# A change to a kernel

A Trainium2 kernel in Tile. Each change is traced through the code before it is run; then its result is given, and at the end why.

## The inputs

From the reference program:

~~~python
D_MODEL = 1024
BATCH = 1
SEQ = 512
DEPTH = 1
A_HEADS = 8
A_DK = 128
A_DV = D_MODEL // A_HEADS
A_QK = A_HEADS * A_DK
A_V = A_HEADS * A_DV
B_HEADS = 4
B_DK = (D_MODEL // 2) // B_HEADS
B_DV = D_MODEL // B_HEADS
B_QK = B_HEADS * B_DK
B_V = B_HEADS * B_DV
GLA_RANK = 16
GLA_TAU = 16.0
CHUNK = 64
N_EXPERTS = 32
TOP_K = 4
D_FF = D_MODEL
SWIGLU_LIMIT = 7.0
SWIGLU_ALPHA = 1.702
MOE_BLOCK = 128
PLE_DIM = 256
LN_EPS = 1e-5
RMS_EPS = 1e-6
DN_ALPHA = (2.0 * DEPTH) ** 0.25
DN_BETA = (8.0 * DEPTH) ** -0.25
IN_SIZES = (A_QK, A_QK, A_V, A_V, B_QK, B_QK, B_V, B_V, GLA_RANK, D_MODEL, D_MODEL)
D_IN = sum(IN_SIZES)
kernel_name = 'hybrid_hgrn2_gla_moe_block'
_first_inputs = setup_inputs
_narrow_inputs = setup_inputs
~~~

The reference program's inputs, by name, type and shape:

~~~text
x: float32 [1, 512, 1024]
p: float32 [1, 1, 512, 256]
emb_ln_g: float32 [1024]
emb_ln_b: float32 [1024]
hgrn_lb: float32 [2, 1024]
w_in: float32 [1, 1024, 9232]
w_gla_up: float32 [1, 16, 512]
b_gla_up: float32 [1, 512]
norm_a_g: float32 [1, 128]
norm_b_g: float32 [1, 256]
w_proj_a: float32 [1, 1024, 1024]
w_proj_b: float32 [1, 1024, 1024]
w_out: float32 [1, 1024, 1024]
ln_mix_g: float32 [1, 1024]
ln_mix_b: float32 [1, 1024]
w_router: float32 [1, 1024, 32]
b_router: float32 [1, 32]
w_gate_up: float32 [1, 32, 1024, 2048]
b_gate_up: float32 [1, 32, 2048]
w_down: float32 [1, 32, 1024, 1024]
b_down: float32 [1, 32, 1024]
w_ple_gate: float32 [1, 1024, 1024]
w_ple_proj: float32 [1, 256, 1024]
ln_moe_g: float32 [1, 1024]
ln_moe_b: float32 [1, 1024]
~~~

## The kernel

This version passes the check below. Parts that the changes do not touch are left out, as marked.

~~~python
import math
from contextlib import ExitStack, nullcontext
import concourse.bass as bass
import concourse.tile as tile
from concourse import mybir
from concourse._compat import with_exitstack
from concourse.masks import make_identity
F32 = mybir.dt.float32
F32R = mybir.dt.float32r
BF16 = mybir.dt.bfloat16
I32 = mybir.dt.int32
U32 = mybir.dt.uint32
# ... lines 13 to 16 left out
PSUM = bass.MemoryType.PSUM
DRAM = bass.MemoryType.DRAM
P = 128
S = 512
NT = S // P
D = 1024
KD = D // P
NE = 32
TOPK = 4
DFF = 1024
LIMIT = 7.0
SW_ALPHA = 1.702
LN_EPS = 1e-5
RMS_EPS = 1e-6
ALPHA = 2.0 ** 0.25
QSCALE = 128.0 ** -0.5
OFF_QA, OFF_FA, OFF_IA, OFF_GA = 0, 1024, 2048, 3072
OFF_QB, OFF_KB, OFF_VB, OFF_RB = 4096, 4608, 5120, 6144
# ... lines 35 to 43 stand in the diff
RING3 = 2
# ... lines 45 to 54 stand in the diff
FETCH_AT = 3
AFTER = 2
# ... lines 57 to 70 stand in the diff
    v_, s_, g_, t_ = nc.vector, nc.scalar, nc.gpsimd, nc.tensor
    def col(vec, n):
        return vec.rearrange("(n p) -> p n", p=P)
    def rowb(vec):
        return vec.rearrange("(o d) -> o d", o=1).to_broadcast([P, vec.shape[0]])
    x = a["x"][0]
    w_in = a["w_in"][0]
    dram = ctx.enter_context(tc.tile_pool(name="dram", bufs=1, space=DRAM))
# ... lines 79 to 83 left out
    h2_d = dram.tile([S, D], F32, name="h2_d")
    y_d = dram.tile([S + P, D], F32, name="y_d")
    b_d = dram.tile([3 * NE, 3 * D], BF16, name="b_d")
    const = ctx.enter_context(tc.tile_pool(name="const", bufs=1, side="left"))
    split = ctx.enter_context(tc.tile_pool(name="split", bufs=3, side="left"))
    ring = ctx.enter_context(tc.tile_pool(name="ring", bufs=3, side="left"))
    vg_pool = ctx.enter_context(tc.tile_pool(name="vg", bufs=3, side="left"))
    hT = ctx.enter_context(tc.tile_pool(name="hT", bufs=4, side="left"))
    psm = ctx.enter_context(tc.tile_pool(name="psm", bufs=4, space=PSUM))
# ... lines 93 to 96 left out
    sp = start.enter_context(tc.tile_pool(name="start", bufs=2, side="right"))
# ... lines 98 to 100 left out
        xt = sp.tile([P, D], F32, name="xt", tag="xt", bufs=4)
# ... lines 102 to 110 left out
            raw = ring.tile([P, 4, 512], F32, name="raw", tag="raw")
# ... lines 112 to 116 left out
    ident = const.tile([P, P], F32, name="ident")
    make_identity(nc, ident)
    mhalf = const.tile([P, NT], F32, name="mhalf")
    v_.memset(mhalf, -0.5)
    ones_f = const.tile([P, P], F32, name="ones_f")
    v_.memset(ones_f, 1.0)
    def broadcast_row(dst, row):
        for i in range(2):
            pt = psm.tile([P, 512], F32, name="pbr", tag="att")
            t_.matmul(pt, ones_f[0:1, :], row[:, i * 512:(i + 1) * 512], start=True, stop=True)
            s_.activation(dst[:, i * 512:(i + 1) * 512], pt, AF.Copy)
    ahead = [SPLIT_AHEAD]
# ... lines 129 to 136 stand in the diff
        return hi, lo
    def mm3(items):
        for ps, (xh, xl), (wh, wl), start, stop, keep in items:
            for x, st in ((xl, start), (xh, False)):
                t_.matmul(ps, wh if keep else x, x if keep else wh, start=st, stop=False)
        for ps, (xh, xl), (wh, wl), start, stop, keep in items:
            t_.matmul(ps, wl if keep else xh, xh if keep else wl, start=False, stop=stop)
    def project(ps_pool, wap, ncols, act, mode, evac, raws=(), tiles=range(NT)):
        blocks = range(ncols // P) if mode == "T" else tiles
# ... lines 146 to 148 left out
        ps = [ps_pool.tile([P, 512], F32, name="proj", tag="proj", bufs=4) for _ in blocks]
# ... lines 150 to 153 left out
                raw = ring.tile([P, kper, ncols], F32, name="raw", tag="raw")
# ... lines 155 to 171 left out
    def row_stats(pool, src, m=P, keep=lambda ins: ins, bufs=1):
        st = pool.tile([m, 2, 6], F32, name="ln_st", tag="ln_st")
        for i in range(2):
            keep(v_.bn_stats(st[:, i, :], src[:, i * 512:(i + 1) * 512]))
        mv = pool.tile([m, 2], F32, name="ln_mv", tag="ln_mv", bufs=bufs)
        keep(v_.bn_aggr(mv, st))
        rs = pool.tile([m, 1], F32, name="ln_rs", tag="ln_rs", bufs=bufs)
        keep(v_.tensor_scalar(rs, mv[:, 1:2], LN_EPS, None, op0=ALU.add))
        g_.tensor_tensor(rs, rs, mhalf[:m, 0:1], op=ALU.pow)
        return mv[:, 0:1], rs
    def normed(dst, src, stats, gb, bb, keep=lambda ins: ins):
        mean, rs = stats
        keep(v_.scalar_tensor_tensor(dst, src, mean, gb, op0=ALU.subtract, op1=ALU.mult))
        keep(v_.scalar_tensor_tensor(dst, dst, rs, bb, op0=ALU.mult, op1=ALU.add))
    def layer_norm(pool, dst, src, gb, bb, m=P):
# ... lines 187 to 193 left out
        for half in range(2):
            pt = psm.tile([P, 4, P], F32, name="pt", tag="att")
# ... lines 196 to 207 left out
    att = ExitStack()
    ap_ = att.enter_context(tc.tile_pool(name="attn", bufs=2, side="right"))
# ... lines 210 to 216 left out
    g_.affine_select(cmask_f, ones_f, pattern=[[1, P]], base=0, channel_multiplier=-1,
                     compare_op=ALU.is_ge, fill=0.0)
# ... lines 219 to 260 left out
        first, last = bs[:, :, 0], bs[:, :, sub - 1]
        r2 = ap_.tile([P, ns], F32, name="r2", tag="r2")
        v_.tensor_tensor(r2, first, last, op=ALU.add)
# ... lines 264 to 268 left out
        s_.activation(qt, en, AF.Exp, scale=gs)
        s_.activation(en, en, AF.Exp, scale=-gs)
        v_.tensor_tensor(qt, qt, q, op=ALU.mult)
        v_.scalar_tensor_tensor(en, k, kmul, en, op0=ALU.mult, op1=ALU.mult)
# ... lines 273 to 303 left out
        for lv, half in enumerate((0, 1, 2, 4, 8, 16, 32, 64)):
# ... lines 305 to 383 left out
                po = psm.tile([P, 512], F32, name="po", tag="att")
# ... lines 385 to 404 left out
                pt = psm.tile([P, 512], F32, name="pt", tag="att")
# ... lines 406 to 439 left out
        bs, ks, qs, vg = {}, {}, {}, {}
# ... lines 441 to 458 left out
        st = {}
# ... lines 460 to 499 left out
        v_.tensor_reduce(fm, flags, axis=AX.X, op=ALU.max)
        v_.tensor_scalar(fm, fm, 1.0, None, op0=ALU.is_gt)
# ... lines 502 to 506 left out
    def join_a(oT):
        for c in range(2):
            gate = (gate_b, gt)[c]
            nc.sync.dma_start(gate, ga_d[4 * c:4 * c + 4].rearrange("i p t -> p i t"))
            def ev(i, ps):
                v_.tensor_tensor(gate[:, i, :], ps, gate[:, i, :], op=ALU.mult)
                if i % 2:
                    g_.dma_start(m1_d[4 * c + i - 1:4 * c + i + 1].rearrange("i p t -> p i t"), gate[:, i - 1:i + 1, :])
            project(psm, a["w_proj_a"][0][:, c * 512:(c + 1) * 512], 512, lambda k: oT[k], "T", ev)
# ... lines 516 to 523 stand in the diff
        v_.tensor_tensor(lrl[:, :, :16], lrw, f32(lrh[:, :, :16]), op=ALU.subtract)
        pl = psm.tile([P, 512], F32, name="pl", tag="proj", bufs=4)
        for k in range(KD):
            xh, xl = h_act(k)
            mm3([(pl, (xh, xl), (lrh[:, k, :], lrl[:, k, :]), k == 0, k == KD - 1, True)])
# ... lines 529 to 532 left out
        bs, ks, qs, vg = {}, {}, {}, {}
        for h in range(4):
            pg = psm.tile([P, 512], F32, name="pg", tag="att")
# ... lines 536 to 559 left out
        st = {}
# ... lines 561 to 610 left out
    last = part_a(None, oTa)
# ... lines 612 to 619 left out
        for u, dst in enumerate((vt, gt)):
# ... lines 621 to 623 left out
    with tc.If(wide[0] > 0):
        with tc.tile_pool(name="rob", bufs=1, side="right") as rp:
# ... lines 626 to 648 left out
    rtc = ctx.enter_context(tc.tile_pool(name="rtc", bufs=1, side="right"))
    ep = ctx.enter_context(tc.tile_pool(name="ep", bufs=1, side="right"))
    h2x = ExitStack()
    h2p = h2x.enter_context(tc.tile_pool(name="h2p", bufs=1, side="right"))
    K4 = NT * TOPK
    brt = rtc.tile([1, NE], F32, name="brt")
    wrw = h2p.tile([P, KD, NE], F32, name="wrw")
    iota_e = rtc.tile([P, NE], F32, name="iota_e")
    iota_s = rtc.tile([P, P], F32, name="iota_s")
    pcol = rtc.tile([P, 1], F32, name="pcol")
# ... lines 659 to 667 stand in the diff
    tixf = rtc.tile([P, NT, TOPK], F32, name="tixf")
    mask = rtc.tile([P, NT, NE], F32, name="mask")
    mask_b = rtc.tile([P, NT, NE], BF16, name="mask_b")
# ... lines 671 to 683 stand in the diff
        nc.gpsimd.dma_start(wrw, a["w_router"][0].rearrange("(k p) e -> p k e", p=P))
        nc.gpsimd.dma_start(brt, a["b_router"][0].rearrange("(o e) -> o e", o=1))
        g_.iota(iota_e, pattern=[[1, NE]], base=0, channel_multiplier=0, allow_small_or_imprecise_dtypes=True)
# ... lines 687 to 710 stand in the diff
            for n in range(NT):
                t_.matmul(pv[:, e, :], ohs[:, n, e, :], ids[:, n, :], start=(n == 0), stop=(n == NT - 1))
        tb = pool.tile([P, ne, 3], F32, name="tb", tag="tb")
# ... lines 714 to 729 stand in the diff
        v_.tensor_tensor(ws, ws, tw[:, :, 2], op=ALU.add)
    def tables(pool, e0, ne, base, gi, si, ws, places):
# ... lines 732 to 739 stand in the diff
    s_.activation(sig_cap, sig_cap, AF.Sigmoid, scale=SW_ALPHA)
    brows = ep.tile([P, 3 * D], BF16, name="brows")
    bhl, bdl = brows[:, :2 * DFF], brows[:, 2 * DFF:]
    sel = ep.tile([P, NE], BF16, name="sel")
    v_.memset(sel, 0.0)
# ... lines 745 to 750 left out
    gb2 = h2p.tile([P, 2, D], F32, name="gb2")
# ... lines 752 to 763 left out
    for c in range(2):
        def ev(i, ps):
# ... lines 766 to 768 left out
            hi = H1[c][:, i, :]
# ... lines 770 to 776 left out
    nc.gpsimd.dma_start(gb2[:, 1, :], rowb(a["ln_mix_b"][0]))
# ... lines 778 to 780 left out
    h2t = plx.enter_context(tc.tile_pool(name="h2t", bufs=1, side="left"))
    plp = plx.enter_context(tc.tile_pool(name="plp", bufs=1, side="left"))
# ... lines 783 to 797 stand in the diff
    ohs_f = ep.tile([P, K4 * NE + NT * M], F32, name="ohs_f", tag="xg")
    oh = ohs_f[:, :K4 * NE].rearrange("p (k e) -> p k e", e=NE)
    ohf = ohs_f[:, K4 * NE:].rearrange("p (n m) -> p n m", m=M)
# ... lines 801 to 804 left out
    ohs0 = rtc.tile([P, NT, 4, P], BF16, name="ohs", tag="ohs")
    lg = psm.tile([P, 4, P], F32, name="plg", tag="att")[:, :, :NE]
    ppv = psm.tile([P, 4, P], F32, name="ppos", tag="att")[:, :, :NE]
# ... lines 808 to 810 left out
        for half in range(2):
            pt = psm.tile([P, 4, P], F32, name="pt", tag="att")
# ... lines 813 to 841 left out
    def place(n, halves=(0, 1)):
# ... lines 843 to 850 left out
    def embed(i):
        n = i % NT
        cs = slice(i // NT * P, (i // NT + 1) * P)
        if n == 0:
            raw = emb["gate"] = plp.tile([P, KD, P], F32, name="rawg", tag="rawg")
            nc.scalar.dma_start(raw, a["w_ple_gate"][0][:, cs].rearrange("(k q) c -> q k c", q=P))
            rawp = emb["proj"] = plp.tile([P, 2, P], F32, name="rawp")
            nc.scalar.dma_start(rawp, a["w_ple_proj"][0][:, cs].rearrange("(k q) c -> q k c", q=P))
            emb["out"] = plp.tile([P, NT, P], F32, name="stg")
        t = slice(n * P, (n + 1) * P)
        pg = psm.tile([P, 512], F32, name="ple", tag="att")
        for k in range(KD):
            t_.matmul(pg[:, :P], H2[:, k, t], emb["gate"][:, k, :], start=(k == 0), stop=(k == KD - 1))
        for k in range(2):
            t_.matmul(pg[:, P:2 * P], pT[:, k, t], emb["proj"][:, k, :], start=(k == 0), stop=(k == 1))
        dst = emb["out"][:, n, :]
        s_.activation(dst, pg[:, :P], AF.Sigmoid)
        v_.tensor_tensor(dst, pg[:, P:2 * P], dst, op=ALU.mult)
        if n == NT - 1:
            nc.gpsimd.dma_start(y_d[:S, cs].rearrange("(n q) c -> q n c", q=P), emb["out"], accum_op=ALU.add)
# ... lines 871 to 873 left out
        items = []
# ... lines 875 to 882 left out
        return {n: psm.tile([P, 512], F32, name="proj", tag="proj", bufs=4) for n in tiles}
    def add_out(c, ps):
        cs = slice(c * 512, (c + 1) * 512)
# ... lines 886 to 888 left out
        held, ps = [], out_banks((0, 1))
# ... lines 890 to 894 left out
        pt = psm.tile([P, 512], F32, name="pt", tag="att")
# ... lines 896 to 901 left out
    ps = out_banks((2, 3))
# ... lines 903 to 908 left out
    ps = out_banks((2, 3))
    held = []
    for m in range(4):
        held.append(out_parts(0, m))
        if m == 0:
            out_sums(ps, 0, held[0], True, False)
    ahead[0] = 0
    for n in (2, 3):
# ... lines 917 to 930 stand in the diff
    place(0)
    second_norm(2)
    logits(2)
    second_norm(3)
    place(1, (0,))
    choose(2, 3)
    logits(3)
    place(1, (1,))
    place(2, (0,))
    chosen = choose(3, 4)
    place(2, (1,))
    low_after += [chosen] * 3
# ... lines 943 to 949 stand in the diff
        t2 = tmp.rearrange("p (e f) -> p e f", f=NE)
        v_.tensor_tensor(t2, key[:, None, :].to_broadcast([P, NE, NE]), key[:, :, None].to_broadcast([P, NE, NE]),
                         op=ALU.is_gt)
        v_.tensor_reduce(rank, t2, axis=AX.X, op=ALU.add)
        one = tmp[:, :NE]
        v_.tensor_tensor(one, rank, sel, op=ALU.mult)
        mine = rtc.tile([P, 1], F32, name="mine")
        v_.tensor_reduce(mine, one, axis=AX.X, op=ALU.add)
        v_.tensor_scalar(sel_by, ranks_c, mine, None, op0=ALU.is_equal)
# ... lines 959 to 967 left out
        v_.tensor_reduce(chosen_place, t3, axis=AX.X, op=ALU.add)
        v_.tensor_tensor(t3, oh, rank[:, None, :].to_broadcast([P, K4, NE]), op=ALU.mult)
        v_.tensor_reduce(chosen_rank, t3, axis=AX.X, op=ALU.add)
# ... lines 971 to 983 left out
    def first_tables():
        pc = psm.tile([P, 512], F32, name="pcnt", tag="att")
        for n in range(NT):
            t_.matmul(pc[:, :NE], ones_b, mask_b[:, n, :], start=(n == 0), stop=(n == NT - 1))
        with tc.issue_after(chosen):
            sort_experts(pc[:, :NE])
        cap = rtc.tile([P, NE], F32, name="cap")
        caps(cap)
        v_.tensor_tensor(cap, pc[:, :NE], cap, op=ALU.subtract)
        cm = rtc.tile([1, 1], F32, name="cm")
# ... lines 994 to 1010 stand in the diff
        v_.tensor_reduce(sm, ex, axis=AX.X, op=ALU.add)
# ... lines 1012 to 1025 stand in the diff
            s_.activation(tmp, hr[:, n, :], AF.Copy, scale=ALPHA)
            nc.scalar.dma_start(y_d[n * P:(n + 1) * P, :], tmp)
        nc.scalar.dma_start(y_d[S:], hr[:, 0, :])
    def more_experts(pool, ps_pool, e, gi_d, si_d, ws_d):
        de = bass.ds(e, 1)
        ge = pool.tile([P, 1], I32, name="ge")
# ... lines 1032 to 1035 left out
        xg = pool.tile([P, D], F32, name="xgo", tag="xgo")
        g_.indirect_dma_start(out=xg, out_offset=None, in_=h2_d,
                              in_offset=bass.IndirectOffsetOnAxis(ap=ge, axis=0))
        def turned(src):
            dst = pool.tile([P, KD, P], F32, name="turned", tag="turned")
            for half in range(2):
                pt = ps_pool.tile([P, 4, P], F32, name="pto", tag="att")
                for j in range(4):
                    k = half * 4 + j
                    t_.transpose(pt[:, j, :], src[:, k * P:(k + 1) * P], ident)
                v_.tensor_copy(dst[:, half * 4:half * 4 + 4, :], pt)
            return dst
        xT = turned(xg)
        pg = [ps_pool.tile([P, 512], F32, name=f"pgo{i}", tag="proj", bufs=4) for i in range(4)]
# ... lines 1050 to 1069 left out
        po = [ps_pool.tile([P, 512], F32, name=f"poo{i}", tag="att") for i in range(2)]
        for k in range(KD):
            raw = pool.tile([P, D], F32, name="wdo", bufs=2)
# ... lines 1073 to 1075 left out
        og = pool.tile([P, D], F32, name="ogo")
        bt = pool.tile([P, D], F32, name="bdo")
        nc.sync.dma_start(bt, a["b_down"][0][de, :].to_broadcast([P, D]))
        for j in range(2):
            c = slice(j * 512, (j + 1) * 512)
            v_.tensor_tensor(og[:, c], po[j], bt[:, c], op=ALU.add)
            s_.activation(og[:, c], og[:, c], AF.Copy, scale=we)
# ... lines 1083 to 1131 stand in the diff
        return fetched
    keep = tc.keep_in_program_order
    side = []
    def take_step():
        if side:
            side.pop(0)()
    def norm_steps():
        got = {}
        def first(n):
            mean, rs = got[n] = row_stats(ep, yts[n], keep=keep, bufs=NT + 1)
            if n in POOL_ROWS:
                g_.tensor_tensor(mean, mean, rs, op=ALU.mult)
                g_.tensor_scalar(mean, mean, -1.0, None, op0=ALU.mult)
        def second(n):
            if n in POOL_ROWS:
# ... lines 1147 to 1183 stand in the diff
        else:
            wg_e, wd_e = a["w_gate_up"][0][e:e + 1], a["w_down"][0][e:e + 1]
            pick = sel[:, e:e + 1]
# ... lines 1187 to 1189 left out
            return wd_e[:, 2 * u * P:(2 * u + 2) * P, :].rearrange("o (j p) d -> p (o j) d", j=2)
        if e == NE - 1:
            yr = rows_to_add_to(e)
# ... lines 1193 to 1295 stand in the diff
    plx.close()
    most = nc.values_load(over[0:1, 0:1], min_val=0, max_val=S)
    gi_d = dram.tile([NE, P], I32, name="gi_d")
# ... lines 1299 to 1306 stand in the diff
                             tixf.rearrange("p n k -> p (n k)")[:, :, None].to_broadcast([P, K4, NE]), op=ALU.is_equal)
            weight_parts(ohn)
            capn = oc.tile([P, NE], F32, name="capn")
            caps(capn)
            v_.tensor_tensor(pos1, pos1, capn[:, None, :].to_broadcast([P, NT, NE]), op=ALU.subtract)
        for blk in range((S - SHORT_CAP + P - 1) // P):
            base = blk * P
            with tc.If(most > base):
                with tc.tile_pool(name="ov", bufs=1, side="left") as op:
                    gi = op.tile([P, NE], I32, name="gio")
                    si = op.tile([P, NE], I32, name="sio")
                    ws = op.tile([P, NE], F32, name="wso")
                    for e0 in range(0, NE, 8):
                        es = slice(e0, e0 + 8)
# ... lines 1321 to 1325 left out
        with tc.tile_pool(name="fin", bufs=1, side="left") as fp:
            gb3 = fp.tile([P, D], F32, name="gb3")
            bb3 = fp.tile([P, D], F32, name="bb3")
# ... lines 1329 to 1353 left out
~~~

## The check

Each version is built for the chip and then run in the instruction-level simulator with its race detector on. The run must end, and the outputs must be finite and agree with the reference within bounds. A version can fail by a data race, a semaphore race, a deadlock, NaN or inf, wrong values, a read of memory that it has not written, or a refusal by the build. The simulator fills memory that was never written with NaN and refuses most reads of bytes that still belong to an earlier tile. Tile gives a tile its slot at its first write; tiles of one tag take their slots in the order in which the code first writes them, while other ready work may be reordered; a deadlock over slots is found when the kernel is built. The race detector takes semaphore waits and drains, with what follows from them, as order. Queue order serves between TensorE's matmuls and transposes, except in the row-tile case below; on another engine it does not order a compute instruction's write after an earlier compute instruction's read, whatever the distance. It also counts as data races, when nothing orders them, two engines on one PSUM bank and 32-partition quadrant, reads included; two matmuls from different row tiles of one tiling mode into one bank and quadrant; and two Pool instructions in which different Q7 cores both read or both write the same 16 partitions, the cores being counted from each operand's start partition. A wait on an engine's compute instruction covers its earlier compute instructions. Most reads of SBUF or PSUM bytes last written under another tensor's name are refused, padding included.

## Change 1, to the kernel above

~~~diff
--- before.py
+++ after.py
@@ -35,9 +35,11 @@
 OFF_LR, OFF_GTA, OFF_GTB = 7168, 7184, 8208
 RANGE_32 = 80.0
 RANGE_SUB = 140.0
+BLOCKS = ((0, 64), (64, 32))
 CAP = 96
 SHORT_CAP = 64
-SHORT = 12
+SHORT_AT = range(7, 32, 2)
+SHORT = len(SHORT_AT)
 FIXED = 2
 SPLIT_AHEAD = 300
 ORDER = "0gb1w2w3"
@@ -45,10 +47,7 @@
 FREE = 3
 LATE = 4
 TURN_AT = 3
-HALF_AT = 1
 TABLES_AT = 3
-TAB = 2
-LAST = 1
 NORM_AT = 17
 STEPS = "0 142 5367"
 POOL_ROWS = (0, 1)
@@ -57,14 +56,14 @@
 def f32(ap):
     return ap.bitcast(F32)
 def order_of_ranks():
-    n = NE - FIXED - 1
-    short = [i * SHORT // n != (i + 1) * SHORT // n for i in range(n)]
-    longer, shorter = iter(range(FIXED, NE - 1 - SHORT)), iter(range(NE - 1 - SHORT, NE - 1))
-    ranks = list(range(FIXED)) + [next(shorter if b else longer) for b in short] + [NE - 1]
-    return ranks, [False] * FIXED + short + [False]
+    short = [e in SHORT_AT for e in range(NE)]
+    longer, shorter = iter(range(NE - SHORT)), iter(range(NE - SHORT, NE))
+    return [next(shorter if b else longer) for b in short], short
 RANKS, IS_SHORT = order_of_ranks()
-def slots(e):
-    return SHORT_CAP if IS_SHORT[e] else CAP
+def blocks(e):
+    return [(i, first, n, P // n) for i, (first, n) in enumerate(BLOCKS[:1] if IS_SHORT[e] else BLOCKS)]
+def by_parts(rows, n):
+    return rows.rearrange("s (j d) -> (s j) d", j=n)
 @with_exitstack
 def block_kernel(ctx: ExitStack, tc: tile.TileContext, a: dict, out: bass.AP):
     nc = tc.nc
@@ -129,8 +128,8 @@
     low_after = []
     def split_parts(src, shape, tag="w"):
         with tc.high_priority(offset=ahead[0]):
-            hi = split.tile(shape, F32R, name="hi_" + tag, tag="hi")
-            lo = split.tile(shape, F32R, name="lo_" + tag, tag="lo")
+            both = split.tile([P, 2] + shape[1:], F32R, name="parts_" + tag, tag="parts")
+            hi, lo = both[:, 0], both[:, 1]
             s_.activation(hi, src, AF.Copy)
             with tc.issue_after(low_after.pop()) if low_after else nullcontext():
                 v_.tensor_tensor(lo, src, f32(hi), op=ALU.subtract)
@@ -516,8 +515,8 @@
     def part_b(lmask, oT, lead):
         lrw = ap_.tile([P, KD, 16], F32, name="lrw", tag="lrw", bufs=1)
         nc.sync.dma_start(lrw, w_in[:, OFF_LR:OFF_LR + 16].rearrange("(k p) c -> p k c", p=P))
-        lrh = split.tile([P, KD, P], F32R, name="lrh", tag="hi")
-        lrl = split.tile([P, KD, P], F32R, name="lrl", tag="lo")
+        lrs = split.tile([P, 2, KD, P], F32R, name="lrs", tag="parts")
+        lrh, lrl = lrs[:, 0], lrs[:, 1]
         v_.memset(f32(lrh), 0.0)
         v_.memset(f32(lrl), 0.0)
         s_.activation(lrh[:, :, :16], lrw, AF.Copy)
@@ -659,9 +658,9 @@
     dump = rtc.tile([P, 1], F32, name="dump")
     ones_b = rtc.tile([P, P], BF16, name="ones_b")
     tri = rtc.tile([P, P], BF16, name="tri")
-    gidx = rtc.tile([P, NE], I32, name="gidx")
-    sidx = rtc.tile([P, NE], I32, name="sidx")
-    wslot = rtc.tile([P, NE], F32, name="wslot")
+    gidx = rtc.tile([P, NE, 2], I32, name="gidx")
+    sidx = rtc.tile([P, NE, 2], I32, name="sidx")
+    wslot = rtc.tile([P, NE, 2], F32, name="wslot")
     over = rtc.tile([1, 1], I32, name="over")
     top = rtc.tile([P, NT, 8], F32, name="top")
     tix = rtc.tile([P, NT, 8], U32, name="tix")
@@ -671,13 +670,15 @@
     pos1 = rtc.tile([P, NT, NE], F32, name="pos1")
     place1 = rtc.tile([P, NT, NE], F32, name="place1")
     ranks_c = rtc.tile([P, NE], F32, name="ranks_c")
+    slot_of = rtc.tile([P, 2, P], BF16, name="slot_of")
+    row_mul = rtc.tile([P, 4], F32, name="row_mul")
+    row_add = rtc.tile([P, 4], F32, name="row_add")
     key = rtc.tile([P, NE], F32, name="key")
     key_c = rtc.tile([P, NE], F32, name="key_c")
     rank = rtc.tile([P, NE], F32, name="rank")
     order = rtc.tile([1, NE], I32, name="order")
     ex = rtc.tile([P, NT, TOPK], F32, name="ex")
-    before = rtc.tile([P, NT, LAST], F32, name="before")
-    others = rtc.tile([P, NT, LAST], F32, name="others")
+    token1 = rtc.tile([P, NT], F32, name="token1")
     ids = rtc.tile([P, NT, 3], BF16, name="ids")
     wparts = rtc.tile([P, NT, NE, 3], BF16, name="wparts")
     def routing_setup():
@@ -687,24 +688,37 @@
         g_.iota(iota_s, pattern=[[1, P]], base=1, channel_multiplier=0, allow_small_or_imprecise_dtypes=True)
         g_.iota(pcol, pattern=[[0, 1]], base=0, channel_multiplier=1, allow_small_or_imprecise_dtypes=True)
         v_.tensor_scalar(dump, pcol, float(S), None, op0=ALU.add)
+        v_.memset(row_add, 0.0)
+        for i, first, n, parts in blocks(0):
+            for c in (i, i + 2):
+                v_.memset(row_mul[:, c:c + 1], float(parts))
+            for j in range(parts):
+                r = slice(j * n, j * n + n)
+                v_.tensor_copy(slot_of[:, i, r], iota_s[:, first:first + n])
+                for c in (i, i + 2):
+                    v_.memset(row_add[r, c:c + 1], float(j))
         for i, r in enumerate(RANKS):
             g_.memset(ranks_c[:, i:i + 1], float(r))
         v_.tensor_scalar(key_c, iota_e, -1.0, float(NE), op0=ALU.mult, op1=ALU.add)
         for i in range(FIXED):
             v_.memset(key_c[:, i:i + 1], float((FIXED + 1 - i) * 32 * (S + 1) * 2))
-        v_.memset(key_c[:, NE - 1:], -float(32 * (S + 1) * 2))
         v_.memset(ones_b, 1.0)
         v_.tensor_scalar(tri, iota_s, -1.0, pcol, op0=ALU.add, op1=ALU.is_gt)
         for n in range(NT):
             v_.memset(ids[:, n, 0:1], float(n * P))
-            v_.tensor_scalar(others[:, n, :], pcol.to_broadcast([P, LAST]), float(n * P + 1), None, op0=ALU.add)
+            v_.tensor_scalar(token1[:, n:n + 1], pcol, float(n * P + 1), None, op0=ALU.add)
             v_.tensor_copy(ids[:, n, 1:2], pcol)
         v_.memset(ids[:, :, 2:3], 1.0)
     def one_hot_slots(ohs, n, e0, ne, base, places):
         v_.scalar_tensor_tensor(
             ohs[:, n], places[:, n, e0:e0 + ne, None].to_broadcast([P, ne, P]), float(-base),
             iota_s[:, None, :].to_broadcast([P, ne, P]), op0=ALU.add, op1=ALU.is_equal)
-    def table_rows(pool, ohs, ne, gi, si):
+    def block_slots(ohs, e0):
+        for n in range(NT):
+            for j in range(2):
+                v_.tensor_tensor(ohs[:, n, 2 * j:2 * j + 2], place1[:, n, e0 + j:e0 + j + 1, None].to_broadcast([P, 2, P]),
+                                 slot_of, op=ALU.is_equal)
+    def table_rows(pool, ohs, ne, gi, si, parts):
         pt = psm.tile([P, 512], F32, name="ptab", tag="att")
         pv = pt[:, :ne * 3].rearrange("p (e c) -> p e c", c=3)
         for e in range(ne):
@@ -714,16 +728,20 @@
         v_.tensor_copy(tb.rearrange("p e c -> p (e c)"), pt[:, :ne * 3])
         ti = pool.tile([P, ne], F32, name="ti", tag="ti")
         v_.tensor_tensor(ti, tb[:, :, 0], tb[:, :, 1], op=ALU.add)
-        v_.tensor_copy(gi, ti)
         em = pool.tile([P, ne], F32, name="em", tag="em")
         v_.tensor_scalar(em, tb[:, :, 2], -1.0, 1.0, op0=ALU.mult, op1=ALU.add)
-        v_.scalar_tensor_tensor(si, em, dump, ti, op0=ALU.mult, op1=ALU.add)
-    def table_weights(pool, ohs, e0, ne, ws):
+        v_.scalar_tensor_tensor(em, em, dump, ti, op0=ALU.mult, op1=ALU.add)
+        for rows, dst in ((ti, gi), (em, si)):
+            if parts:
+                v_.tensor_tensor(rows, rows, row_mul, op=ALU.mult)
+                v_.tensor_tensor(rows, rows, row_add, op=ALU.add)
+            v_.tensor_copy(dst, rows)
+    def table_weights(pool, ohs, e0, ne, per, ws):
         pt = psm.tile([P, 512], F32, name="ptab", tag="att")
         pv = pt[:, :ne * 3].rearrange("p (e c) -> p e c", c=3)
         for e in range(ne):
             for n in range(NT):
-                t_.matmul(pv[:, e, :], ohs[:, n, e, :], wparts[:, n, e0 + e, :], start=(n == 0), stop=(n == NT - 1))
+                t_.matmul(pv[:, e, :], ohs[:, n, e, :], wparts[:, n, e0 + e // per, :], start=(n == 0), stop=(n == NT - 1))
         tw = pool.tile([P, ne, 3], F32, name="tw", tag="tw")
         v_.tensor_copy(tw.rearrange("p e c -> p (e c)"), pt[:, :ne * 3])
         v_.tensor_tensor(ws, tw[:, :, 0], tw[:, :, 1], op=ALU.add)
@@ -732,8 +750,10 @@
         ohs = pool.tile([P, NT, ne, P], BF16, name="ohs", tag="ohs")
         for n in range(NT):
             one_hot_slots(ohs, n, e0, ne, base, places)
-        table_rows(pool, ohs, ne, gi, si)
-        table_weights(pool, ohs, e0, ne, ws)
+        table_rows(pool, ohs, ne, gi, si, False)
+        table_weights(pool, ohs, e0, ne, 1, ws)
+    def pair(t, e0):
+        return t[:, e0:e0 + 2, :].rearrange("p e i -> p (e i)")
     M = CAP
     sig_cap = ep.tile([P, 1], F32, name="sig_cap")
     v_.memset(sig_cap, LIMIT)
@@ -783,15 +803,7 @@
     moe2 = ExitStack()
     ring3 = moe2.enter_context(tc.tile_pool(name="ring3", bufs=RING3, side="right"))
     shp = moe2.enter_context(tc.tile_pool(name="shp", bufs=1, side="right"))
-    picks = [shp.tile([P, 2, SHORT_CAP], BF16, name=f"pick{i}") for i in range(2)]
-    for t in picks:
-        v_.memset(t, 0.0)
-    shift = shp.tile([P, P], F32R, name="shift")
-    v_.memset(f32(shift), 0.0)
-    v_.tensor_copy(shift[SHORT_CAP:, :SHORT_CAP], ident[SHORT_CAP:, SHORT_CAP:])
-    lows = [shp.tile([P, 512], F32R, name=f"lows{i}") for i in range(2)]
-    for t in lows:
-        v_.memset(f32(t[:SHORT_CAP, :]), 0.0)
+    xs, as_ = [shp.tile([P, KD, CAP], F32, name=f"turned{i}") for i in range(2)]
     pT = plp.tile([P, 2, S], F32, name="pT")
     ptile = ep.tile([P, NT, 256], F32, name="ptile", tag="xg")
     nc.gpsimd.dma_start(ptile, a["p"][0, 0].rearrange("(n q) d -> q n d", q=P))
@@ -917,14 +929,10 @@
         for m in range(1, 4):
             out_sums({n: ps[n]}, m, held[m], False, m == 3)
         add_out(0, {n: ps[n]})
-    xt, at = [hT.tile([P, 2, KD, M], F32R, name=f"turned{i}", tag="A") for i in range(2)]
-    for t in (xt, at):
-        g_.tensor_copy(t[:, 0, 0, :1], ones_f[:, :1])
     px = [psm.tile([P, 4, P], F32, name="px", tag="proj", bufs=4) for _ in range(2)]
-    zeros_b = rtc.tile([1, 512], BF16, name="zeros_b")
-    v_.memset(zeros_b, 0.0)
     def frame(half, start):
-        t_.matmul(px[half].rearrange("p k m -> p (k m)"), ones_b[0:1, :], zeros_b, start=start, stop=not start)
+        nothing, one = sel[0:1, 1:2].to_broadcast([1, P]), ones_b[0:1, 0:1].to_broadcast([1, 512])
+        t_.matmul(px[half].rearrange("p k m -> p (k m)"), nothing, one, start=start, stop=not start)
     frame(0, True)
     frame(1, True)
     choose(0, 2)
@@ -943,7 +951,6 @@
     for half in range(2):
         place(3, (half,))
         frame(half, False)
-    v_.tensor_copy(before, ppv[:, :, NE - LAST:])
     def sort_experts(pc):
         tmp = ep.tile([P, D], F32, name="tmp", tag="og")
         v_.scalar_tensor_tensor(key, pc, 32.0, key_c, op0=ALU.mult, op1=ALU.add)
@@ -994,17 +1001,8 @@
         v_.tensor_reduce(cm, cap[0:1, :], axis=AX.X, op=ALU.max)
         v_.tensor_scalar(cm, cm, 0.0, None, op0=ALU.max)
         v_.tensor_copy(over, cm)
-        le = slice(NE - LAST, NE)
-        cnt = rtc.tile([P, LAST], F32, name="cnt")
-        v_.tensor_copy(cnt, pc[:, le])
-        v_.tensor_tensor(others, others, before, op=ALU.subtract)
-        v_.tensor_tensor(others, others, cnt[:, None, :].to_broadcast([P, NT, LAST]), op=ALU.add)
-        v_.tensor_tensor(before, mask[:, :, le], others, op=ALU.mult)
-        v_.tensor_tensor(others, others, before, op=ALU.subtract)
-        v_.tensor_tensor(place1[:, :, le], place1[:, :, le], others, op=ALU.add)
-        for n in range(NT):
-            one_hot_slots(ohs0, n, 0, 4, 0, place1)
-        table_rows(rtc, ohs0, 4, gidx[:, :4], sidx[:, :4])
+        block_slots(ohs0, 0)
+        table_rows(rtc, ohs0, 4, pair(gidx, 0), pair(sidx, 0), True)
         v_.tensor_tensor(ex, top[:, :, :TOPK], top[:, :, 0:1].to_broadcast([P, NT, TOPK]), op=ALU.subtract)
         s_.activation(ex, ex, AF.Exp)
         sm = rtc.tile([P, NT], F32, name="sm")
@@ -1012,14 +1010,35 @@
         v_.reciprocal(sm, sm)
         v_.tensor_tensor(ex, ex, sm[:, :, None].to_broadcast([P, NT, TOPK]), op=ALU.mult)
         weight_parts(oh)
-        table_weights(rtc, ohs0, 0, 4, wslot[:, :4])
+        table_weights(rtc, ohs0, 0, 4, 2, pair(wslot, 0))
     def caps(dst):
-        v_.tensor_scalar(dst, rank, float(NE - 1 - SHORT), float(SHORT_CAP - CAP), op0=ALU.is_ge, op1=ALU.mult)
+        v_.tensor_scalar(dst, rank, float(NE - SHORT), float(SHORT_CAP - CAP), op0=ALU.is_ge, op1=ALU.mult)
         v_.tensor_scalar(dst, dst, float(CAP), None, op0=ALU.add)
-        v_.memset(dst[:, NE - 1:], float(CAP))
     def main_tables(e0):
-        es = slice(e0, e0 + 4)
-        tables(rtc, e0, 4, 0, gidx[:, es], sidx[:, es], wslot[:, es], place1)
+        ohs = rtc.tile([P, NT, 4, P], BF16, name="ohs", tag="ohs")
+        block_slots(ohs, e0)
+        table_rows(rtc, ohs, 4, pair(gidx, e0), pair(sidx, e0), True)
+        table_weights(rtc, ohs, e0, 4, 2, pair(wslot, e0))
+    def fill_last():
+        mine = rtc.tile([P, NT], F32, name="mine_f", tag="tw")
+        mine_b = rtc.tile([P, NT], BF16, name="mine_b")
+        place = place1[:, :, NE - 1]
+        v_.tensor_scalar(mine, place, 0.0, None, op0=ALU.is_gt)
+        v_.tensor_copy(mine_b, mine)
+        pm = psm.tile([P, 512], F32, name="plast", tag="att")
+        for n in range(NT):
+            for i in range(n):
+                t_.matmul(pm[:, n:n + 1], ones_b, mine_b[:, i:i + 1], start=(i == 0), stop=False)
+            t_.matmul(pm[:, n:n + 1], tri, mine_b[:, n:n + 1], start=(n == 0), stop=True)
+        for n in range(NT):
+            t_.matmul(pm[:, NT:NT + 1], ones_b, mine_b[:, n:n + 1], start=(n == 0), stop=(n == NT - 1))
+        counts = rtc.tile([P, NT + 1], F32, name="counts", tag="tb")
+        v_.tensor_copy(counts, pm[:, :NT + 1])
+        v_.tensor_tensor(token1, token1, counts[:, :NT], op=ALU.subtract)
+        v_.tensor_scalar(token1, token1, counts[:, NT:], None, op0=ALU.add)
+        v_.tensor_scalar(mine, mine, -1.0, 1.0, op0=ALU.mult, op1=ALU.add)
+        v_.tensor_tensor(token1, token1, mine, op=ALU.mult)
+        v_.tensor_tensor(place, place, token1, op=ALU.add)
     def scaled_rows():
         for n in range(NT):
             tmp = ep.tile([P, D], F32, name="tmp", tag="og")
@@ -1083,49 +1102,42 @@
         g_.indirect_dma_start(out=y_d, out_offset=bass.IndirectOffsetOnAxis(ap=se, axis=0), in_=og,
                               in_offset=None, compute_op=ALU.add)
     units = [vg_pool] * 2 + [ring3] * RING3 + [vg_pool] + [ring] * 3
-    units += [hT] * 2 + [gb2.rearrange("p j d -> p (j d)")]
+    units += [split] * 3 + [hT] * 4 + [gb2.rearrange("p j d -> p (j d)")]
     units += [hr[:, 2 * i:2 * i + 2, :].rearrange("p j d -> p (j d)") for i in range(2)]
     ctr = [0]
     def unit(src):
         u = units[ctr[0] % len(units)]
         ctr[0] += 1
-        if u in (vg_pool, ring, ring3, hT):
-            raw = u.tile(list(src.shape), F32, name="raw", tag="A" if u is hT else "raw")
+        if u in (vg_pool, ring, ring3, hT, split):
+            raw = u.tile(list(src.shape), F32, name="raw", tag={hT: "A", split: "parts"}.get(u, "raw"))
         else:
             raw = u if len(src.shape) == 2 else u.rearrange("p (j d) -> p j d", j=src.shape[1])
         load = nc.sync.dma_start(raw, src)
         if FREE <= ctr[0] <= len(units):
             tc.keep_in_program_order(load)
         return raw
-    def halve(pt, th, tl, m, half):
-        ks = slice(half * 4, half * 4 + 4)
-        s_.activation(th[:, ks, :m], pt[:, :, :m], AF.Copy)
-        v_.tensor_tensor(tl[:, ks, :m], pt[:, :, :m], f32(th[:, ks, :m]), op=ALU.subtract)
-    def transposed(src, th, tl, m, half):
+    def gather(e):
+        xg = ep.tile([P, D // 2 + D // 4], F32, name="xg", tag="xg")
+        for i, first, n, parts in blocks(e):
+            g_.indirect_dma_start(out=columns_of(xg, i), out_offset=None, in_=by_parts(h2_d, parts),
+                                  in_offset=bass.IndirectOffsetOnAxis(ap=gidx[:, e, i:i + 1], axis=0))
+        return xg
+    def columns_of(t, i):
+        return t[:, :D // 2] if i == 0 else t[:, D // 2:]
+    def turned(src, dst, block, cs):
+        i, first, n, parts = block
         pt = psm.tile([P, 4, P], F32, name="ptr", tag="att")
-        for j in range(4):
-            t_.transpose(pt[:, j, :m], src[:, j * P:(j + 1) * P], ident[:m, :m])
-        halve(pt, th, tl, m, half)
-    def gather(e):
-        m = slots(e)
-        xg = ep.tile([m, D], F32, name="xg", tag="xg")
-        g_.indirect_dma_start(out=xg, out_offset=None, in_=h2_d,
-                              in_offset=bass.IndirectOffsetOnAxis(ap=gidx[:m, e:e + 1], axis=0))
-        return xg
-    def parts_of(t, e):
-        if not IS_SHORT[e]:
-            return t[:, 0], t[:, 1]
-        both = side_by_side(t)
-        return both[:, :, 0, :], both[:, :, 1, :]
-    def side_by_side(t):
-        flat = t.rearrange("p a k m -> p (a k m)")[:, :KD * 2 * SHORT_CAP]
-        return flat.rearrange("p (k a m) -> p k a m", k=KD, a=2)
+        for j, c in enumerate(cs):
+            t_.transpose(pt[:, j, :], columns_of(src, i)[:, c * P:(c + 1) * P], ident)
+        s_.activation(dst[:, :, first:first + n].rearrange("p (j c) t -> p c j t", j=parts)[:, cs[0]:cs[-1] + 1],
+                      pt[:, :len(cs), :].rearrange("p c (j t) -> p c j t", j=parts), AF.Copy)
     def turn_tokens(xg, e):
-        for half in range(2):
-            transposed(xg[:, half * 512:(half + 1) * 512], *parts_of(xt, e), slots(e), half)
+        for block in blocks(e):
+            turned(xg, xs, block, range(KD // block[3]))
     def spread(dst, vec):
-        nc.sync.dma_start(bb3[0:1, :], vec.rearrange("(o d) -> o d", o=1))
-        broadcast_row(dst, bb3[0:1, :])
+        row = lasts["bias"][0:1, :]
+        nc.sync.dma_start(row, vec.rearrange("(o d) -> o d", o=1))
+        broadcast_row(dst, row)
     def fetch_rows():
         for n in range(NT):
             fetched = nc.sync.dma_start(yts[n], y_d[n * P:(n + 1) * P, :])
@@ -1147,37 +1159,63 @@
                 shift, rs = got[n]
                 keep(s_.activation(yts[n], yts[n], AF.Identity, scale=rs, bias=shift))
                 g_.tensor_tensor(yts[n], yts[n], gb3, op=ALU.mult)
-                g_.tensor_tensor(yts[n], yts[n], bb3, op=ALU.add)
+                g_.tensor_tensor(yts[n], yts[n], lasts["bias"], op=ALU.add)
             else:
-                normed(yts[n], yts[n], got[n], gb3, bb3, keep)
+                normed(yts[n], yts[n], got[n], gb3, lasts["bias"], keep)
             nc.sync.dma_start(out[n * P:(n + 1) * P, :], yts[n])
         def wait():
             pass
         side.extend([wait] * NORM_AT)
         for c in STEPS:
             side.append(wait if c == " " else lambda c=c: (first if c < "4" else second)(int(c) % 4))
-    def rows_of(e):
-        return bass.IndirectOffsetOnAxis(ap=sidx[:M, e:e + 1], axis=0)
+    def rows_of(e, i):
+        return bass.IndirectOffsetOnAxis(ap=sidx[:, e, i:i + 1], axis=0)
     def rows_to_add_to(e):
-        yr = ep.tile([M, D], F32, name="yr", tag="xg")
-        g_.indirect_dma_start(out=yr, out_offset=None, in_=y_d, in_offset=rows_of(e))
+        yr = ep.tile([P, D // 2], F32, name="yr", tag="xg")
+        g_.indirect_dma_start(out=yr, out_offset=None, in_=by_parts(y_d, 2), in_offset=rows_of(e, 0))
         return yr
-    def last_rows(e, po, yr):
+    def half_rows(dst, src):
         for j in range(2):
-            c = slice(j * 512, (j + 1) * 512)
-            keep(v_.scalar_tensor_tensor(yr[:, c], po[j][:M, :], wslot[:M, e:e + 1], yr[:, c], op0=ALU.mult, op1=ALU.add))
-        stats = row_stats(ep, yr, M, keep, NT + 1)
+            r = slice(j * SHORT_CAP, (j + 1) * SHORT_CAP)
+            s_.activation(dst[r, :], src[r, j * 512:(j + 1) * 512], AF.Copy)
+    def last_rows(e, po, yr, gain2, bias2):
+        keep(v_.scalar_tensor_tensor(yr, po, wslot[:, e, 0:1], yr, op0=ALU.mult, op1=ALU.add))
+        st = ep.tile([P, 6], F32, name="last_st")
+        mv = ep.tile([P, 2], F32, name="last_mv")
+        keep(v_.bn_stats(st, yr))
+        keep(v_.bn_aggr(mv, st))
+        pb = psm.tile([P, 512], F32, name="pboth", tag="att")[:, :2]
+        t_.matmul(pb, mean_of_two, mv, start=True, stop=True)
+        mr = ep.tile([P, 2], F32, name="last_mr")
+        keep(v_.tensor_tensor(mv[:, 0:1], mv[:, 0:1], pb[:, 0:1], op=ALU.subtract))
+        keep(v_.tensor_tensor(mv[:, 0:1], mv[:, 0:1], mv[:, 0:1], op=ALU.mult))
+        keep(v_.scalar_tensor_tensor(mr[:, 1:2], mv[:, 0:1], LN_EPS, pb[:, 1:2], op0=ALU.add, op1=ALU.add))
+        keep(v_.tensor_copy(mr[:, 0:1], pb[:, 0:1]))
+        g_.tensor_tensor(mr[:, 1:2], mr[:, 1:2], mhalf[:, 0:1], op=ALU.pow)
         while side:
             take_step()
-        normed(yr, yr, stats, gb3[:M], bb3[:M], keep)
-        g_.indirect_dma_start(out=out, out_offset=rows_of(e), in_=yr, in_offset=None)
+        normed(yr, yr, (mr[:, 0:1], mr[:, 1:2]), gain2, bias2, keep)
+        g_.indirect_dma_start(out=by_parts(out, 2), out_offset=rows_of(e, 0), in_=yr, in_offset=None)
     yts = [H2[:, 2 * n:2 * n + 2, :].rearrange("p k t -> p (k t)") for n in range(NT)]
     gb3 = pT.rearrange("p k t -> p (k t)")
-    bb3 = plp.tile([P, D], F32, name="bb3", tag="rawg")
+    lasts = {}
     done = []
+    def embeds(e):
+        while len(done) < min(e + 1 + (e >= NE - 7) + (e >= NE - 5), NE):
+            embed(len(done))
+            done.append(e)
+    def products(block, ps, x, w, start=False, stop=False, cs=None, closed=False):
+        i, first, n, parts = block
+        for j in range(parts):
+            cols = w.rearrange("p m (j c) -> p m j c", j=parts)[:, :, j, :]
+            m, c = cols.shape[1:]
+            dst = ps[j * n:(j + 1) * n, :m * c].rearrange("p (m c) -> p m c", m=m)
+            if cs is not None:
+                dst, cols = dst[:, :, cs], cols[:, :, cs]
+            t_.matmul(dst, x, cols, start=start, stop=stop, skip_group_check=closed)
     def expert(e):
-        m, short = slots(e), IS_SHORT[e]
-        if RANKS[e] != e or FIXED <= e < NE - 1:
+        short = IS_SHORT[e]
+        if e >= FIXED:
             number = nc.values_load(order[0:1, e:e + 1], engines=[mybir.EngineType.SP], min_val=0, max_val=NE - 1)
             wg_e, wd_e = a["w_gate_up"][0][bass.ds(number, 1)], a["w_down"][0][bass.ds(number, 1)]
             pick = sel_by[:, e:e + 1]
@@ -1193,103 +1231,123 @@
             fetched = fetch_rows()
             norm_steps()
         xg = gather(e + 1) if 0 < e < NE - 1 else None
-        if short:
-            picked = picks[e % 2]
-            s_.activation(picked[:, 0, :], pick.to_broadcast([P, SHORT_CAP]), AF.Copy)
-            pick = picked.rearrange("p a m -> p (a m)")
-        else:
-            pick = pick.to_broadcast([P, m])
-        rows = P if short else m
-        def biases(ps, src):
-            for i, t in enumerate(ps):
-                t_.matmul(t[:rows, :], pick, src[:, i * 512:(i + 1) * 512], start=True, stop=False)
-        pg = [psm.tile([P, 512], F32, name="pg", tag="proj", bufs=4) for i in range(4)]
-        biases(pg, bhl)
-        sgs = rtc.tile([m, 2, 512], F32, name="sgs", tag="ohs")
-        def activate(j):
-            sg, up = sgs[:, j, :], ep.tile([m, 512], F32, name="up", tag="up")
-            s_.activation(sg, pg[j][:m, :], AF.Sigmoid, scale=SW_ALPHA)
-            v_.tensor_scalar(up, pg[2 + j][:m, :], LIMIT + 1.0, 1.0 - LIMIT, op0=ALU.min, op1=ALU.max)
-            v_.scalar_tensor_tensor(sg, sg, sig_cap[:m], up, op0=ALU.min, op1=ALU.mult)
-            v_.scalar_tensor_tensor(sg, pg[j][:m, :], LIMIT, sg, op0=ALU.min, op1=ALU.mult)
-        def halves(wh, wl, j):
-            return wh[:, j * 512:(j + 1) * 512], wl[:, j * 512:(j + 1) * 512]
-        def products(t, k, items, last):
-            if short:
-                both = side_by_side(t)[:, k].rearrange("p a m -> p (a m)")
-                for part in range(2):
-                    for ps, w in items:
-                        t_.matmul(ps, both, w[part], start=False, stop=last and part == 1)
-            else:
-                mm3([(ps[:m, :], (t[:, 0, k, :m], t[:, 1, k, :m]), w, False, last, False) for ps, w in items])
-        def join(ps):
-            if short:
-                for t, low in zip(ps, lows):
-                    s_.activation(low[SHORT_CAP:, :], t[SHORT_CAP:, :], AF.Copy)
-                    t_.matmul(t, shift, low, start=False, stop=True, skip_group_check=True)
+        first, *more = blocks(e)
+        bias_up = bhl.rearrange("p (m c) -> p m c", m=2)
+        bias_down = bdl.rearrange("p (m c) -> p m c", m=1)
+        def tokens(t, k, block):
+            return t[:, k, block[1]:block[1] + block[2]]
+        def up(k, raw, **how):
+            w = raw.rearrange("p (m c) -> p m c", m=2)
+            for i in range(2):
+                products(first, pg[i], tokens(xs, k, first), w[:, i:i + 1], **how)
+                take_step()
+        def up_more(k, raw, **how):
+            for block in more:
+                products(block, pq, tokens(xs, k, block), raw.rearrange("p (m c) -> p m c", m=2), **how)
+        pg = [psm.tile([P, 512], F32, name="pg", tag="proj", bufs=4) for i in range(2)]
+        for i in range(2):
+            products(first, pg[i], pick.to_broadcast([P, first[2]]), bias_up[:, i:i + 1], True)
+        for block in more:
+            pq = psm.tile([P, 512], F32, name="pq", tag="proj", bufs=4)
+            products(block, pq, pick.to_broadcast([P, block[2]]), bias_up, True)
+        sgs = rtc.tile([P, D // 2 + D // 4], F32, name="sgs", tag="ohs")
+        def activate(gate, up, dst, n):
+            tmp = ep.tile([P, n], F32, name="up", tag="up")
+            s_.activation(dst, gate, AF.Sigmoid, scale=SW_ALPHA)
+            v_.tensor_scalar(tmp, up, LIMIT + 1.0, 1.0 - LIMIT, op0=ALU.min, op1=ALU.max)
+            v_.scalar_tensor_tensor(dst, dst, sig_cap, tmp, op0=ALU.min, op1=ALU.mult)
+            v_.scalar_tensor_tensor(dst, gate, LIMIT, dst, op0=ALU.min, op1=ALU.mult)
         late = []
         for k in range(KD):
             if e == 0 and k == TABLES_AT:
                 first_tables()
                 xg = gather(1)
+                main_tables(2)
             raw = unit(rows_up(k))
+            late.append((k, raw))
             if k < KD - LATE:
-                for h in range(2):
-                    wh, wl = split_parts(raw[:, h * D:(h + 1) * D], [P, D])
-                    products(xt, k, [(pg[2 * h + j], halves(wh, wl, j)) for j in range(2)], False)
-                    take_step()
-            else:
-                late.append((k, raw))
-        for j in range(2):
+                up(k, raw)
+                if k % 2:
+                    for old in late:
+                        up_more(*old)
+                    late = []
+        if short:
+            for h in range(2):
+                cs = slice(h * 256, (h + 1) * 256)
+                for k, raw in late:
+                    up(k, raw, cs=cs, stop=k == KD - 1, closed=h == 1)
+                activate(pg[0][:, cs], pg[1][:, cs], sgs[:, cs], 256)
+            turned(sgs, as_, first, range(2))
+        else:
             for k, raw in late:
-                wh, wl = split_parts(raw.rearrange("p (h j c) -> p h j c", h=2, j=2)[:, :, j, :], [P, 2, 512])
-                products(xt, k, [(pg[2 * h + j], (wh[:, h, :], wl[:, h, :])) for h in range(2)], k == KD - 1)
-                take_step()
-            join([pg[j], pg[2 + j]])
-            activate(j)
-            if j == 0:
-                transposed(sgs[:, 0, :], *parts_of(at, e), m, 0)
+                up(k, raw, stop=k == KD - 1)
+            activate(pg[0], pg[1], sgs[:, :512], 512)
+            for k, raw in late:
+                up_more(k, raw, stop=k == KD - 1)
+            activate(pq[:, :256], pq[:, 256:], sgs[:, 512:], 256)
+            turned(sgs, as_, first, range(4))
         if e == NE - 2:
+            lasts["bias"] = plp.tile([P, D], F32, name="bb3", tag="rawg")
+            lasts["gain2"] = plp.tile([P, NT, P], F32, name="stg").rearrange("p n c -> p (n c)")
             spread(gb3, a["ln_moe_g"][0])
+            half_rows(lasts["gain2"], gb3)
         if e == NE - 1:
-            spread(bb3, a["ln_moe_b"][0])
+            spread(lasts["bias"], a["ln_moe_b"][0])
         while len(done) < min(e + 1 + (e >= NE - 7) + (e >= NE - 5), NE):
             embed(len(done))
             done.append(e)
-        po = [psm.tile([P, 512], F32, name="po", tag="att") for i in range(2)]
-        biases(po, bdl)
-        for u in range(4):
-            if e == NE - 1 and u >= FETCH_AT:
+        po = psm.tile([P, 512], F32, name="po", tag="att")
+        products(first, po, pick.to_broadcast([P, first[2]]), bias_down, True)
+        for block in more:
+            turned(sgs, as_, block, range(2))
+            pq = psm.tile([P, 512], F32, name="pq", tag="att")
+            products(block, pq, pick.to_broadcast([P, block[2]]), bias_down, True)
+        todo = []
+        for i, u in enumerate((0, 2, 1, 3) if short else range(4)):
+            if e == NE - 1 and i >= FETCH_AT:
                 with tc.issue_after(fetched.ins):
                     raw = unit(rows_down(u))
             else:
                 raw = unit(rows_down(u))
-            if u == HALF_AT:
-                transposed(sgs[:, 1, :], *parts_of(at, e), m, 1)
-            if u == TURN_AT and xg is not None:
+            if short and i == 1:
+                turned(sgs, as_, first, range(2, 4))
+            if i == TURN_AT and xg is not None:
                 turn_tokens(xg, e + 1)
             for h in range(2):
-                k = 2 * u + h
-                wh, wl = split_parts(raw[:, h, :], [P, D])
-                products(at, k, [(po[j], halves(wh, wl, j)) for j in range(2)], k == KD - 1)
+                products(first, po, tokens(as_, 2 * u + h, first), raw[:, h:h + 1, :], stop=i == 3 and h == 1)
                 take_step()
-        join(po)
-        og = ep.tile([m, D], F32, name="og", tag="og")
-        for j in range(2):
-            s_.activation(og[:, j * 512:(j + 1) * 512], po[j][:m, :], AF.Copy, scale=wslot[:m, e:e + 1])
+                todo.append((2 * u + h, raw[:, h:h + 1, :]))
+            if i % 2:
+                for block in more:
+                    for k, w in todo:
+                        products(block, pq, tokens(as_, k, block), w, stop=k == KD - 1)
+                todo = []
+        og = ep.tile([P, D // 2 + D // 4], F32, name="og", tag="og")
+        for i, _, n, parts in blocks(e):
+            s_.activation(columns_of(og, i), (po, pq)[i][:, :D // parts] if i else po, AF.Copy, scale=wslot[:, e, i:i + 1])
         if e == NE - 1:
+            bias2 = xs.rearrange("p k t -> p (k t)")[:, :D // 2]
+            half_rows(bias2, lasts["bias"])
             while len(side) > AFTER:
                 take_step()
-            last_rows(e, po, yr)
+            last_rows(e, po, yr, lasts["gain2"], bias2)
             return og
-        g_.indirect_dma_start(out=y_d, out_offset=bass.IndirectOffsetOnAxis(ap=sidx[:m, e:e + 1], axis=0),
-                              in_=og, in_offset=None, compute_op=ALU.add)
+        for i, _, n, parts in blocks(e):
+            g_.indirect_dma_start(out=by_parts(y_d, parts), out_offset=rows_of(e, i), in_=columns_of(og, i), in_offset=None,
+                                  compute_op=ALU.add)
+    mean_of_two = shp.tile([P, P], F32, name="mean_of_two")
+    for j in range(2):
+        for i in range(2):
+            r, c = (slice(x * SHORT_CAP, (x + 1) * SHORT_CAP) for x in (j, i))
+            g_.tensor_scalar(mean_of_two[r, c], ident[r, r], 0.5, None, op0=ALU.mult)
     for half in range(2):
-        halve(px[half], xt[:, 0], xt[:, 1], M, half)
+        s_.activation(xs[:, half * 4:half * 4 + 4, :], px[half][:, :, :M], AF.Copy)
     scaled_rows()
     for e in range(NE):
-        if e % 4 == TAB and e + 4 - TAB < NE:
-            main_tables(e + 4 - TAB)
+        if e % 2 == 0 and 0 < e < NE - 2:
+            if e == NE - 4:
+                fill_last()
+            main_tables(e + 2)
         og = expert(e)
     moe2.close()
     h2x.close()
@@ -1299,8 +1357,8 @@
     si_d = dram.tile([NE, P], I32, name="si_d")
     ws_d = dram.tile([NE, P], F32, name="ws_d")
     with tc.If(most > 0):
-        g_.indirect_dma_start(out=y_d, out_offset=bass.IndirectOffsetOnAxis(ap=sidx[:M, NE - 1:NE], axis=0),
-                              in_=og, in_offset=None, compute_op=ALU.add)
+        g_.indirect_dma_start(out=by_parts(y_d, 2), out_offset=bass.IndirectOffsetOnAxis(ap=sidx[:, NE - 1, 0:1], axis=0),
+                              in_=og[:, :D // 2], in_offset=None, compute_op=ALU.add)
         with tc.tile_pool(name="ovc", bufs=1, side="left") as oc:
             ohn = oc.tile([P, K4, NE], F32, name="ohn")
             v_.tensor_tensor(ohn, iota_e[:, None, :].to_broadcast([P, K4, NE]),
~~~

### Trace

1. The diff, in order.
- Constants: `BLOCKS`, `SHORT_AT = range(7, 32, 2)`, 13 short experts; `HALF_AT`, `TAB` and `LAST` go. `NORM_AT = 17`, `STEPS` and `TABLES_AT` stay as context.
- `order_of_ranks`, `blocks`, `by_parts` replace `slots`.
- `split_parts`, `lrs`: one 8 KiB tag "parts" for "hi" and "lo".
- `gidx`, `sidx`, `wslot` become [P, NE, 2]; `slot_of`, `row_mul`, `row_add`, `token1` are new.
- `block_slots`, `table_rows(parts)`, `table_weights(per)`, `main_tables`, `fill_last`: routing tables, PSUM tag "att".
- `xs`, `as_`: [P, 8, 96] F32 in `shp`; `picks`, `shift`, `lows` go.
- `frame`: zeros taken from `sel[0:1, 1:2]`.
- `units` gains `split` and all four `hT` slots.
- `gather`, `turned`, `products`, `expert`: half and quarter rows, column tiles of 64 and 32 partitions, fp32 weights.
- `spread`, `lasts`, `half_rows`, `last_rows`: the final norm with `lasts["bias"]` (tag "rawg") and `lasts["gain2"]` ("stg").
- Tail: the overflow write uses `og[:, :D // 2]`.

2. Ranks. `SHORT = len(range(7, 32, 2))` = 13. Is expert 31 short? 31 is in the range, so `IS_SHORT[31]` is True and `blocks(31)` is `[(0, 0, 64, 2)]`. Expert 0: `[(0,0,64,2),(1,64,32,4)]`. `caps` uses rank ≥ 19, which matches 32 − 13.

3. Index tables. For `e0`, four columns are (e0,0),(e0,1),(e0+1,0),(e0+1,1). `row_mul` holds 2,4,2,4. `row_add` is 0 on rows 0–63 and 1 on rows 64–127 in columns 0 and 2; it steps 0,1,2,3 by 32 rows in columns 1 and 3. All of `slot_of` is written: for i=0 two runs of 64 and for i=1 four runs of 32. Row index `token*2+j` agrees with `"s (j d) -> (s j) d"`. Empty slots go to row S+p of `y_d`, which has S+P rows. The question of an out-of-range index closes there.

4. Turning. Block 0: `xg[:, :512]`, partition j*64+slot, columns j*512.. of the token. Transpose c fills `pt[:, c, j*64+slot]`, and the copy to `"p (j c) t -> p c j t"` puts it at k = 4j+c. Block 1: 4 parts of 32, c in 0..1, k = 2j+c, tokens 64..95. Both agree with the row blocks of the weights. In the short case the order (0, 2, 1, 3) reads k = 0,1,4,5 first, which is what `turned(..., range(2))` wrote; the second call, at i=1, supplies 2,3,6,7 before i=2.

5. PSUM. Do the two `products` matmuls into one bank collide? Each contracts all 128 partitions and writes partitions j*n, so they are column tiles, not row tiles. The Trainium skill (PSUM — Partial Sum Buffer) says that different column tiles may be in one bank at once, and that `first_mm` clears only the quadrants written. Bias starts are per quadrant, so neither clears the other. With `cs`, the later half accumulates on bits set by the bias; no start follows. The read of columns 0:256 beside matmuls into 256:512 is on one tensor's bank, which the scheduler serializes. Banks: "proj" needs 2+1 of 4; "att" holds `po`, `pq` and a passing `ptr`.

6. `pq` in a short expert. Is `(po, pq)[i]` a name error? The tuple sits in the true arm of `... if i else po`, and i is 0 for a short expert; it is not evaluated.

7. Slots of tag "ohs". In expert 0 `sgs` is created before `main_tables(2)` creates its `ohs`, but a slot goes at first write: `ohs0`, then `ohs` at k=3, then `sgs` in `activate`. That is code order. `split` raw tiles are [P, 2048] F32 = 8 KiB, equal to "parts". `shp` loses 512+512+4096 and gains 6144+512 bytes; the growth is 1536 bytes, and `zeros_b` gives back 1024.

8. Tags "rawg" and "stg". `embed` writes these while `done` < 32. At e=29 the bound is min(29+1+1+1, 32) = 32, so the embeds end there. At e=30 `lasts["bias"]` takes "rawg" and `lasts["gain2"]` takes "stg" after their last use.

9. Who writes `lasts["bias"]`? At e=30, `spread(gb3, ...)` does `row = lasts["bias"][0:1, :]` and a DMA of the gain to that one partition; `broadcast_row` writes `gb3`. Nothing else at e=30 writes it. The full write is at e=31: `spread(lasts["bias"], a["ln_moe_b"][0])`, placed after the whole up projection and `activate`. So rows 1–127 have no bytes under this name until that call.

10. Who reads it first? `second(n)` for n in `POOL_ROWS = (0, 1)` does `g_.tensor_tensor(yts[n], yts[n], lasts["bias"], op=ALU.add)` on all 128 partitions. It is reached through `side`. `norm_steps()` runs near the start of expert 31 and fills `side` with 17 waits, then one entry for each of the ten characters of "0 142 5367".
Pop 18: `first(0)`. Pop 19: wait. Pop 20: `first(1)`. Pop 21: "4", which is not < "4", so `second(0)`. Pop 22: `first(2)`. Pop 23: wait. Pop 24: "5", `second(1)`.

11. How many pops come before the spread at e=31? `up` has `take_step()` inside `for i in range(2)`, two per call. k = 0..3 call `up` once each: 8 pops. Since 31 is short, the late loop runs h = 0, 1 over four raws: 8 calls of `up`, 16 pops. Total 24. In the earlier version the count was 4·2 = 8 plus 2·4 = 8, that is 16, below `NORM_AT = 17`, so every step fell behind the spread. Now pop 21 comes at h=1: after 8 + 8 pops, h=1 gives pops 17,18 (k=4), 19,20 (k=5), 21,22 (k=6), 23,24 (k=7).

12. Does any line hold the read back? `take_step` pops at once; `second` looks up `lasts["bias"]`, which exists since e=30, so no key error stops it. Dependencies follow program order: the add is traced before the full write, so the scheduler orders that later write after the read, not before. The slot was last filled by `rawg`; rows 1–127 carry bytes of that other tensor, row 0 carries gain values. `keep_in_program_order` moves none of this.

13. The rest of the last expert. `half_rows(bias2, lasts["bias"])` and `normed` in `last_rows` come after the spread. `mean_of_two` is written in all four quarters before the loop. `xs` as `bias2` is used after its last matmul read. No second fault shows there.

14. Forecast. The step-10 read at pop 21 precedes the step-9 write on every schedule, and it touches bytes last written under the name `rawg`. The simulator should refuse that Pool add in expert 31; if it were let through, rows 0–255 of the output would have a wrong bias. No build refusal or race was found ahead of it.

Verdict before the run: it reads memory that it has not written, or goes out of bounds (chance of passing: 4 in 100).

### Result

The version read memory that it had not written, or went out of bounds.

~~~text
RuntimeError: Attempt to read data for sbuf tensor bb3_16975 (id: 1789) accessed memory that's potentially conflicting with
  - rawg_16316 (line 867, id: 1733)
~~~

## Trying a fix

Step 11 already finds this fault: 24 pops now precede the expert-31 bias spread, but `NORM_AT` stayed 17. Steps 9, 10 and 12 explain the message: `bb3_16975` is `lasts["bias"]`, read on rows that still hold `rawg_16316` bytes, the `embed` tile of line 867.

~~~diff
--- before.py
+++ after.py
@@ -49,5 +49,5 @@
 TURN_AT = 3
 TABLES_AT = 3
-NORM_AT = 17
+NORM_AT = 25
 STEPS = "0 142 5367"
 POOL_ROWS = (0, 1)
~~~

With 25 waits, `first(0)` is pop 26 and `second(0)` pop 29, both in the down loop and after the full write of `lasts["bias"]`. The 24 + 8 pops leave three of 35 entries; the `AFTER` loop takes one and `last_rows` two, as before the change. No tile or byte is added. A wrong value or a race in the new `last_rows` path could still have been hidden, but its arithmetic and layouts agree. Chance of passing: 84 in 100.

The patched version passed the check.

The run confirms that later steps close the fault, and that no other one in the simulator lay behind it; the patched version was not run on a chip. This cures the fault: `second(0)` now reads a fully written bias. It gives up only the chance to norm rows beside the up projection. Filling `lasts["bias"]` in expert 30, behind the gain's spread, is another place to mend; no run tested it.

## Why change 1 failed

The rule that decides the case, that most reads of SBUF or PSUM bytes last written under another tensor's name are refused, comes from the check. The pop counts come from the code. Before the change, only 16 pops preceded the spread of the bias, fewer than `NORM_AT = 17`, so the waits alone kept every norm step behind it. A chip would be harmed too: by the code, the add would take stale gate weights as bias (not run).

The trace in hindsight. The forecast was right, by the real cause. Steps 10 and 11 decided it: pops 21 and 24 and the total of 24 recount correctly, as do the old 16 and step 7's 1536 bytes.

Step 14 is false in "rows 0–255 of the output would have a wrong bias": the last expert's scatter into `out` rewrites 64 rows with `bias2`, and `fill_last` fills the places that its own tokens leave free with the lowest-numbered other tokens, so not all 256 rows would stay wrong.

Step 3 closes indices by "which has S+P rows", true of `y_d` only; `out` has S rows, and `fill_last` keeps that scatter inside it.

The patched version, different only in `NORM_AT`, passed, which settles in the simulator the doubts of steps 5 to 8.

To carry over. When a change adds steps to a loop that also pops a queue of deferred work, recount the pops made before each buffer's full write and compare them with the delay constant, above all where one tile is first used as a one-row scratch.
